# A change to a kernel

A Trainium2 kernel in raw Bass. Each change is traced through the code before it is run; then its result is given, and at the end why.

## The inputs

From the reference program:

~~~python
D_MODEL = 1024
BATCH = 1
SEQ = 256
DEPTH = 2
M_HEADS = 4
M_HEAD_DIM = 128
M_WIDTH = M_HEADS * M_HEAD_DIM
M_CONV = 4
M_CHUNK = 128
M_INIT = -1e30
ROPE_DIM = 64
ROPE_THETA = 10000.0
S_HEADS = 8
S_HEAD_DIM = ROPE_DIM
S_WIDTH = S_HEADS * S_HEAD_DIM
S_KV_RANK = 256
IDX_HEADS = 4
IDX_DIM = ROPE_DIM
IDX_TOPK_MAX = 256
S_QBLOCK = 64
DA_HEADS = 4
DA_HEAD_DIM = ROPE_DIM
DA_V_DIM = 2 * DA_HEAD_DIM
DA_WIDTH = DA_HEADS * DA_V_DIM
DA_QBLOCK = 128
N_BRANCH = 3
BRANCH_WIDTH = 512
FF_DIM = ((8 * D_MODEL + 3 * 256 - 1) // (3 * 256)) * 256
EPS = 1e-6
_SEG_SIZES = (
    2 * M_WIDTH,
    M_WIDTH,
    M_WIDTH,
    2 * M_HEADS,
    S_WIDTH,
    S_KV_RANK,
    IDX_HEADS * IDX_DIM,
    IDX_DIM,
    IDX_HEADS,
    2 * DA_HEADS * DA_HEAD_DIM,
    2 * DA_HEADS * DA_HEAD_DIM,
    DA_WIDTH,
    N_BRANCH * D_MODEL,
)
IN_COLS = sum(_SEG_SIZES)
RET_HEADS = 4
RET_QK_DIM = D_MODEL // RET_HEADS
RET_V_DIM = 2 * RET_QK_DIM
RET_V_TOTAL = RET_HEADS * RET_V_DIM
def setup_inputs(seed=0):
    out = dict(first_inputs(seed))
    for name, value in second_inputs(seed + 1).items():
        if name != "x":
            out[name + "_2"] = value
    return out
def setup_inputs(seed=0):
    import zlib
    import numpy as np
    out = dict(_drawn_inputs(seed))
    spreads = {}
    factors = {'b_gate': 2.691,
     'dsa_kv_norm_g': 3.349,
     'dsa_q_norm_g': 3.19,
     'dsa_k_norm_g': 8.0,
     'norm_ffn0_2': 3.4,
     'norm_final_2': 22.844,
     'norm_mix0_2': 4.488,
     'norm_mix1_2': 8.0,
     'norm_ffn1_2': 64.0}
    for name, (base, spread) in spreads.items():
        noise = np.random.default_rng([zlib.crc32(name.encode()), seed]).standard_normal(out[name].shape)
        drawn = base * np.exp(spread * noise) if base else spread * noise
        out[name] = __import__('jax').numpy.asarray(drawn.astype(out[name].dtype))
    for name, factor in factors.items():
        out[name] = (out[name] * factor).astype(out[name].dtype)
    return out
~~~

## The kernel

This version passes the check below. Parts that the changes do not touch are left out, as marked.

~~~python
import math
from contextlib import ExitStack
import numpy as np
import concourse.bass as bass
from concourse import mybir
F32 = mybir.dt.float32
F32R = mybir.dt.float32r
I32 = mybir.dt.int32
ALU = mybir.AluOpType
ACT = mybir.ActivationFunctionType
AX = mybir.AxisListType
P = 128
D = 1024
KT = D // P
SEQ = 256
TT = SEQ // P
DEPTH = 2
HALF = 512
# ... lines 19 to 31 left out
RH = 4
D_FF = 3584
NE = 8
# ... lines 35 to 40 stand in the diff
EXPERT_SPLIT = NE * (4 * GROUPS + 2 * len(DOWN_SPLIT))
ZF = TT * (IN_COLS - C_O)
# ... lines 43 to 55 left out
G_MIX0, G_FFN0, G_MIX1, G_FFN1, G_CW2 = 126, 134, 142, 150, 158
G_ROWS = 182
class Signal:
    def __init__(self, name, sem):
        self.name, self.sem = name, sem
        self.marked, self.seen = 0, {}
    def tick(self, n=1):
        self.marked += n
        return n
class Engine:
    def __init__(self, eng, name, points):
        self.eng, self.name = eng, name
        self.points, self.at_point = points, {}
    def next(self, sig, n=1):
        sig.seen[self.name] = sig.seen.get(self.name, 0) + n
        return sig.seen[self.name]
    def latest(self, sig):
        return sig.marked
    def point(self, name, sig):
        i = self.at_point[name, sig.name] = self.at_point.get((name, sig.name), -1) + 1
        return self.points[name][i][sig.name]
def build(nc, a, out):
    ctx = ExitStack()
    with ctx:
        def sb(name, shape, dt=F32):
            return ctx.enter_context(nc.sbuf_tensor(name, shape, dt))
        def signal(name):
            return Signal(name, ctx.enter_context(nc.semaphore(name)))
        const = sb("const", [P, K_COLS])
        gcol = sb("gcol", [P, G_ROWS])
        qk_gain = sb("qk_gain", [P, 4, DEPTH, HD])
        gateb = sb("gateb", [M_HEADS, DEPTH * 2])
        bgate = sb("bgate", [DEPTH * 6, HALF])
# ... lines 89 to 101 stand in the diff
        fin_g = ybuf[:, K2_COLS:K2_COLS + D]
        tmp = sb("tmp", [P, 4, HALF])
        msel = sb("msel", [P, 384])
        rowf = ybuf[0:M_HEADS, 4 * SEQ:12 * SEQ].rearrange("p (r t) -> p r t", t=SEQ)
        xsum = sb("xsum", [P, 4, TT])
        hsum = sb("hsum", [P, 4, 80])
# ... lines 108 to 116 left out
        cz = sb("causal2", [P, SEQ])
        top8 = sb("top8", [P, 8])
        rt = sb("rt", [P, 12, TT, NE])
        cmp = sb("cmp", [P, 2, NE * NE])
# ... lines 121 to 126 stand in the diff
            z = mx("z", [P, ZF])
            v_ext = mx("v_ext", [P, TT, M_HEADS, M_DH + 1])
            CP = KT * (SEQ + 3)
            qkbuf = mx("qkbuf", [P, CP + KT * SEQ])
# ... lines 131 to 133 left out
            pbuf = mx("pbuf", [P, 6, HALF])
# ... lines 135 to 138 left out
        with ExitStack() as ffns:
            def fx(name, shape, dt=F32R):
# ... lines 141 to 160 stand in the diff
        putT = ckvT
        ysb = xnT[:, :, :].rearrange("p (s k) t -> p s (k t)", s=2)
        R_LOGIT, R_RANK, R_M0, R_M1, R_TMP, R_MASK, R_GATE, R_SLOT = range(8)
        hb = tmp[:, 0:2, :]
        sg = tmp[:, 2:4, :]
        loaded = [signal(f"weights_loaded{i}") for i in range(RING)]
        params = signal("params_loaded")
        stored = signal("stored")
        used = signal("weights_used")
        for_act = signal("bank_for_act")
        for_dve = signal("bank_for_dve")
        act_freed = signal("act_emptied")
# ... lines 173 to 178 stand in the diff
        act_step = signal("act_step")
        dve_step = signal("dve_step")
# ... lines 181 to 185 left out
        xs_act = signal("xs_by_act")
        xs_dve = signal("xs_by_dve")
# ... lines 188 to 200 left out
        sig_act = signal("sigmoids")
        mrg_dve = signal("merged")
# ... lines 203 to 211 stand in the diff
        pick_dve = signal("pick_ready")
        late = signal("second_tables_loaded")
# ... lines 214 to 219 stand in the diff
            return w[r * 256:(r + 1) * 256, :].rearrange("(k p) c -> p k c", p=P)
        def place(n, shape):
            k, c = shape
            return ring[:, n % RING, 0:k * c].rearrange("p (k c) -> p k c", k=k)
        gates_after = dict(z=2, kv=2, mlstm=0, dsa=1, diff=1)
# ... lines 225 to 230 stand in the diff
        z_chunks = [(C_V, 512), (C_O, 512)] + [(C_SQ + 438 * i, 438) for i in range(6)]
        g_chunks = [(C_G + 512 * i, 512) for i in range(6)]
# ... lines 233 to 236 left out
        block = ctx.enter_context(nc.Block())
        @block.tensor
        def _(eng):
# ... lines 240 to 246 stand in the diff
            def take(shape):
                n = issued[0]
                issued[0] += 1
                eng.wait_ge(loaded[n % RING].sem, 16 * (n // RING + 1))
                return place(n, shape)
            def take_split(shape):
                issued[0] += 1
                n_split[0] += 1
                unit_of_split.append(issued[0] - 1)
# ... lines 256 to 261 stand in the diff
            def fill(pool):
                i = turn.get(pool, 0)
                turn[pool] = i + 1
                b = pool[i % len(pool)]
                free_bank(b)
                return b
            def hand(ins, b, who):
                sig, banks = (for_act, act_banks) if who == "act" else (for_dve, dve_banks)
                ins.then_inc(sig.sem, sig.tick())
                banks.append(b)
                last[b] = [(act_freed if who == "act" else dve_freed, sig.marked)]
            ALL = tuple(range(8))
            LOW = (0, 1, 2, 3)
            def mm(o, l, r, first, final, **kw):
                return nc.tensor.matmul(o, l, r, start=first, stop=final, **kw)
            def point(name):
                points.setdefault(name, []).append(
                    {act_freed.name: for_act.marked, dve_freed.name: for_dve.marked})
            def read(ins, units):
                if ins is not None:
                    ins.then_inc(used.sem, used.tick())
# ... lines 283 to 287 left out
            def mm3(o, l, r, first, final):
                mm(o, l(0), r(0), first, False)
                mm(o, l(0), r(1), False, False)
                return mm(o, l(1), r(0), False, final)
            def transposes(src_of, n_src, who, pool=ALL, rows=P):
                b = fill(pool)
                for i in range(n_src):
                    ins = nc.tensor.transpose(bank[b][:, i * P:i * P + rows], src_of(i), ident[0:rows, 0:rows])
                hand(ins, b, who)
                last_bank[0] = b
            def norm_transposes():
                eng.wait_ge(xs_act.sem, pe.next(xs_act))
                eng.wait_ge(xs_dve.sem, pe.next(xs_dve))
                for kp in range(4):
                    transposes(lambda i: xs[:, i % 2, (2 * kp + i // 2) * P:(2 * kp + i // 2 + 1) * P], 4,
                               "act" if kp % 2 == 0 else "dve")
            def give_low(b):
                last[b].append((x_low, x_low.marked + x_low.tick()))
                low_banks.append(b)
            def ffn_input():
                eng.wait_ge(xs_act.sem, pe.next(xs_act))
                eng.wait_ge(xs_dve.sem, pe.next(xs_dve))
                for kp in range(4):
                    transposes(lambda i: xs[:, i % 2, (2 * kp + i // 2) * P:(2 * kp + i // 2 + 1) * P], 4, "act")
# ... lines 312 to 317 stand in the diff
                eng.wait_ge(dve_freed.sem, pe.point("xnT", dve_freed))
            def token_major(w_views, n, lhs, ntile, who, pool=ALL, bias=None):
                for tt in range(TT):
                    b = fill(pool)
# ... lines 322 to 332 left out
            def chunk(n, who, bias=None):
                views = [take((4, n)), take((4, n))]
                token_major(views, n, xn_tile, KT, lambda tt: who, bias=bias)
                read_by(for_act, 2)
            def feature_major(who, tiles=4):
                views = [take((4, 512)), take((4, 512))]
                for fp in range(2):
                    b = fill(ALL)
                    for f in range(2):
                        for k in range(KT):
                            c = (2 * fp + f) * P
                            ins = mm(bank[b][:, f * SEQ:(f + 1) * SEQ], views[k // 4][:, k % 4, c:c + P],
                                     xnT[:, k, :], k == 0, k == KT - 1)
                    hand(ins, b, who)
                read_by(for_act if who == "act" else for_dve, 2)
            def to_x(lhs, ntile, units):
                bs = [fill(ALL) for _ in range(4)]
# ... lines 350 to 371 left out
            def gate_or_up(n, who, big=None):
                b = [fill(LOW), fill(LOW)]
                shape = (4, 512) if n == 512 else (8, 256)
# ... lines 375 to 403 left out
            def down_split(n, first, ends, big=None):
# ... lines 405 to 417 left out
                if ends:
                    who = "dve" if big is None else "act"
# ... lines 420 to 453 left out
            def layer(li):
# ... lines 455 to 512 left out
                for which in (0, 2):
# ... lines 514 to 521 left out
                    if which == 0:
# ... lines 523 to 528 left out
                        for j in range(6):
                            tt, _, hs = score_bank(j)
# ... lines 531 to 584 left out
            def mlstm():
# ... lines 586 to 593 left out
                eng.wait_ge(act_freed.sem, pe.point("z", act_freed))
# ... lines 595 to 608 left out
                for h in range(4):
                    eng.wait_ge(dve_freed.sem, pe.point("weights", dve_freed))
# ... lines 611 to 614 left out
                    hand(ins, b, "dve")
                eng.wait_ge(yb_dve.sem, pe.next(yb_dve))
                for half in range(2):
# ... lines 618 to 666 stand in the diff
            for tt in range(TT):
                for k in range(KT):
                    ins = mm(bank[b][:, tt * NE:(tt + 1) * NE], xn_tile(k, tt), w_rt[:, k, :], k == 0, k == KT - 1)
# ... lines 670 to 681 left out
            eng.wait_ge(dve_freed.sem, pe.point("slots", dve_freed))
            def tokens(e):
                return eng.value_load(cnt[0:1, e:e + 1], min_val=0, max_val=SEQ)
            def gather(big):
                eng.wait_ge(pick_dve.sem, pe.next(pick_dve))
                for pair in ((0, 1), (2, 3)):
                    bs = [fill(LOW) for _ in pair]
# ... lines 689 to 758 left out
        def _(eng):
# ... lines 760 to 762 left out
            def A(out, in_, func, **kw):
                return nc.scalar.activation(out, in_, func, **kw)
            def take():
                eng.wait_ge(for_act.sem, act.next(for_act))
                nth[0] += 1
                return bank[act_banks[nth[0] - 1]]
            def copy(dst, n=HALF, view=None, scale=1.0):
                b = take()
                ins = A(dst, b[:, 0:n] if view is None else view(b), ACT.Copy, scale=scale)
                return ins.then_inc(act_freed.sem, act_freed.tick())
            def roots(o, i):
                eng.wait_ge(mean_sq.sem, act.next(mean_sq))
                A(o, i, ACT.Sqrt).then_inc(root.sem, root.tick())
            def evac_features(gain, dst, pairs):
                for kp in pairs:
                    b = take()
                    for j in range(2):
                        k = 2 * kp + j
                        g = 1.0 if gain is None else gcol[:, gain + k:gain + k + 1]
                        ins = A(dst[:, k, :], b[:, j * SEQ:(j + 1) * SEQ], ACT.Copy, scale=g)
                    ins.then_inc(act_freed.sem, act_freed.tick())
            def norm_root():
                if points_x[0]:
                    eng.wait_ge(dve_freed.sem, act.point("x", dve_freed))
                points_x[0] = True
                for tt in range(TT):
# ... lines 789 to 802 stand in the diff
                A(xs[:, 1, :], x[:, 1, :], ACT.Copy, scale=xsum[:, 3, 1:2]).then_inc(xs_act.sem, xs_act.tick())
                if evacuate is None:
                    evac_features(gain, xnT, (0, 2))
                else:
                    evacuate(gain)
            nth_split = [len(unit_of_split) - EXPERT_SPLIT]
            def expert_high(units):
                for _ in range(units):
# ... lines 811 to 813 left out
                    eng.wait_ge(arrived.sem, 16 * (n // RING + 1))
                    sig, value = split_read[m - SPLITS]
                    eng.wait_ge(sig.sem, value)
                    A(split[:, m % SPLITS, 0, :], ring[:, n % RING, :], ACT.Copy).then_inc(high_act.sem, high_act.tick())
            def gated(n):
                for tt in (1, 0):
                    b = take()
                    ins = A(sg[:, tt, 0:n], b[:, 0:n], ACT.Silu)
                    ins.then_inc(act_freed.sem, act_freed.tick())
# ... lines 823 to 851 left out
            def layer(li):
# ... lines 853 to 919 left out
                for half in range(2):
# ... lines 921 to 923 left out
                    ins.then_inc(act_freed.sem, act_freed.tick())
                gates(len(left))
                eng.wait_ge(act_freed.sem, act.latest(act_freed))
                for tt in range(TT):
                    A(zc(tt, C_G, 3 * D), zc(tt, C_G, 3 * D), ACT.Sigmoid).then_inc(sig_act.sem, sig_act.tick())
# ... lines 929 to 933 left out
            eng.wait_ge(lam_dve.sem, act.next(lam_dve))
# ... lines 935 to 964 stand in the diff
            A(rt2[:, 3, :], rt2[:, 2, :], ACT.Exp).then_inc(exp2_act.sem, exp2_act.tick())
            expert_high(2)
            highs(G_FFN1)
# ... lines 968 to 970 left out
        def _(eng):
            dve = Engine(eng, "dve", points)
            V = nc.vector
            nth, nth_low, nth_split = [0], [0], [0]
            dense_splits = len(unit_of_split) - EXPERT_SPLIT
            def take():
                eng.wait_ge(for_dve.sem, dve.next(for_dve))
                nth[0] += 1
                return bank[dve_banks[nth[0] - 1]]
            def then(ins):
                ins.then_inc(dve_step.sem, dve_step.tick())
                eng.wait_ge(dve_step.sem, dve.latest(dve_step))
            def emptied(ins):
                ins.then_inc(dve_freed.sem, dve_freed.tick())
                eng.wait_ge(dve_freed.sem, dve.latest(dve_freed))
            def bc(ap, n):
                return ap.unsqueeze(len(ap.shape)).broadcast_to([*ap.shape, n])
            def mean_squares(o, i, n):
                V.tensor_scalar(o, i, 1.0 / n, EPS, ALU.mult, ALU.add).then_inc(mean_sq.sem, mean_sq.tick())
# ... lines 990 to 992 left out
            def norm_inverse():
# ... lines 994 to 997 left out
                eng.wait_ge(rstd_dve.sem, dve.latest(rstd_dve))
            def evac_features(gain):
                for kp in (1, 3):
# ... lines 1001 to 1008 left out
                    ins.then_inc(dve_freed.sem, dve_freed.tick())
            def norm(gain, evacuate=None):
                norm_inverse()
                V.tensor_scalar(xs[:, 0, :], x[:, 0, :], xsum[:, 3, 0:1], None,
                                ALU.mult).then_inc(xs_dve.sem, xs_dve.tick())
                (evacuate or evac_features)(gain)
# ... lines 1015 to 1029 stand in the diff
                for _ in range(units):
                    n, m = unit_of_split[nth_split[0]], nth_split[0]
# ... lines 1032 to 1034 left out
                    else:
                        eng.wait_ge(high_act.sem, m - dense_splits + 1)
# ... lines 1037 to 1042 stand in the diff
                        b = take()
                        o = x[:, tt, h * HALF:(h + 1) * HALF]
                        ins = V.tensor_tensor(o, b[:, :], o, ALU.add)
                        ins.then_inc(dve_freed.sem, dve_freed.tick())
                eng.wait_ge(dve_freed.sem, dve.latest(dve_freed))
            def hidden_product(n):
                eng.wait_ge(act_freed.sem, dve.point("gate", act_freed))
                for tt in (1, 0):
                    b = take()
                    ins = V.tensor_tensor(hb[:, tt, 0:n], b[:, 0:n], sg[:, tt, 0:n], ALU.mult)
                    ins.then_inc(dve_freed.sem, dve_freed.tick())
            def hidden_lows(n):
                eng.wait_ge(act_freed.sem, dve.point("turned", act_freed))
                for tt in (1, 0):
# ... lines 1057 to 1060 left out
                    V.tensor_tensor(parts[:, 1, f, c], b[:, 0:n].rearrange("p (f t) -> p f t", t=P),
                                    parts[:, 0, f, c].bitcast(F32),
                                    ALU.subtract).then_inc(hidden_low.sem, 1)
# ... lines 1064 to 1114 left out
            def rope(src, nh, tt, inverse, gain, dst=None, done=None):
# ... lines 1116 to 1129 left out
                sig = done or dve_step
# ... lines 1131 to 1152 left out
            def mlstm_rows(li):
# ... lines 1154 to 1161 left out
                f, i, B, cm = rowf[:, 1, :], rowf[:, 0, :], rowf[:, 3, :], rowf[:, 4, :]
# ... lines 1163 to 1304 left out
                eng.wait_ge(act_freed.sem, dve.point("kv", act_freed))
# ... lines 1306 to 1365 left out
            V.memset(cz[:, 0:P], 0.0)
# ... lines 1367 to 1375 stand in the diff
                u = [tmp[:, j, 0:SEQ] for j in range(4)]
                V.tensor_tensor(u[0], t1, c, ALU.mult)
# ... lines 1378 to 1422 stand in the diff
            r = [rt[:, i, :, :] for i in range(12)]
            emptied(V.tensor_copy(r[R_LOGIT], b[:, 0:16].rearrange("p (t e) -> p t e", t=TT)))
# ... lines 1425 to 1438 left out
            eng.wait_ge(mask_dve.sem, dve.latest(mask_dve))
# ... lines 1440 to 1442 left out
            V.tensor_tensor(rt2[:, 2, :], rt2[:, 1, :], rt2[:, 0, :], ALU.subtract).then_inc(diff2_dve.sem, diff2_dve.tick())
# ... lines 1444 to 1475 left out
        def _(eng):
            pool = Engine(eng, "pool", points)
            nth_split = [0]
            def weights_high(groups):
                first = nth_split[0]
                for i in range(len(groups) + 1):
                    up, dn = group_units(i, groups)
                    for _ in range(2 * up + dn):
# ... lines 1484 to 1487 left out
                        if m - SPLITS >= first:
                            sig, value = split_read[m - SPLITS]
# ... lines 1490 to 1493 left out
                eng.wait_ge(dve_freed.sem, pool.point("mixed", dve_freed))
                weights_high(groups)
        @block.sync
        def _(eng):
# ... lines 1498 to 1522 left out
            def stream(src, shape):
                nonlocal n
                if n >= RING:
                    sig, value = unit_read[n - RING]
                    eng.wait_ge(sig.sem, value)
                eng.dma_start(place(n, shape), src).then_inc(loaded[n % RING].sem, 16)
                n += 1
# ... lines 1530 to 1535 stand in the diff
            def ffn_stream(groups, wg, wu, wd):
                def part(w, c, width):
# ... lines 1538 to 1570 left out
                ffn_stream(groups1, wgu[:, 0:FF1], wgu[:, FF1:2 * FF1], a["w_down"][li])
# ... lines 1572 to 1583 stand in the diff
            eng.wait_ge(out_dve.sem, sp.next(out_dve))
            eng.dma_start(out.rearrange("b (t p) c -> p (b t) c", p=P), xs[:, :, :]).then_inc(stored.sem, stored.tick(16))
            eng.wait_ge(stored.sem, sp.next(stored, 16))
def tables():
# ... lines 1588 to 1594 left out
    for tt in range(TT):
# ... lines 1596 to 1601 left out
    row, col = np.arange(P)[:, None], np.arange(P)[None, :]
# ... lines 1603 to 1639 left out
~~~

## The check

Each version is built for the chip and then run in the instruction-level simulator with its race detector on. The run must end, and the outputs must be finite and agree with the reference within bounds. A version can fail by a data race, a semaphore race, a deadlock, NaN or inf, wrong values, a read of memory that it has not written, or a refusal by the build. The simulator fills memory that was never written with NaN and refuses most reads of bytes that still belong to an earlier tile.

## Change 1, to the kernel above

~~~diff
--- before.py
+++ after.py
@@ -35,6 +35,7 @@
 UNIT = 2048
 RING = 6
 SPLITS = 4
+HALVES = 4
 PARAMS = 24
 GROUPS = D_FF // HALF
 DOWN_SPLIT = (0, 1, 2, 3, 4, 5, 6)
@@ -89,13 +90,10 @@
         w_if = sb("w_if", [P, DEPTH, KT, 8])
         w_rt = sb("w_rt", [P, KT, NE])
         x = sb("x_resid", [P, TT, D])
-        xs = sb("xs", [P, TT, D])
-        xnT = sb("xnT", [P, KT, SEQ])
         ring = sb("ring", [P, RING, UNIT])
         iqT = sb("iqT", [P, 2, SEQ])
         ikT = sb("ikT", [P, SEQ])
         ckvT = sb("ckvT", [P, 2, SEQ])
-        kv = xs
         ybuf = sb("ybuf", [P, 3 * 4 * SEQ])
         yT = ybuf[:, :].rearrange("p (b f t) -> p b f t", b=3, f=4)
         table2 = ybuf[:, 0:K2_COLS]
@@ -121,6 +119,11 @@
         rt2 = sb("rt2", [P, 6, TT])
         cnt = sb("cnt", [P, NE + 1], I32)
         route = sb("route", [P, 2, TT, NE + 1])
+        with ExitStack() as room:
+            oT_high = room.enter_context(nc.sbuf_tensor("oT_high", [P, 2 * KT, SEQ], F32R))
+        xs = sb("xs", [P, TT, D])
+        xnT = sb("xnT", [P, KT, SEQ])
+        kv = xs
         with ExitStack() as mixers:
             def mx(name, shape):
                 return mixers.enter_context(nc.sbuf_tensor(name, shape, F32))
@@ -141,20 +144,29 @@
                 return ffns.enter_context(nc.sbuf_tensor(name, shape, dt))
             parts = fx("parts", [P, 2, KT + 4, SEQ])
             split = fx("split", [P, SPLITS, 2, UNIT])
+        def overlay(name, skip, shape, dt=F32):
+            with ExitStack() as room:
+                if skip:
+                    room.enter_context(nc.sbuf_tensor(name + "_skip", [P, skip // 4], F32))
+                return room.enter_context(nc.sbuf_tensor(name, shape, dt))
+        K = 1024
+        xparts = overlay("xparts", 0, [P, 2, KT, SEQ], F32R)
+        halves = overlay("halves", 24 * K, [P, HALVES, 2, UNIT // 2], F32R)
+        rw = overlay("ret_weights", 16 * K, [P, RH, 384])
+        rg = overlay("ret_gate", 56 * K, [P, RH, TT, HALF])
+        oT_low = overlay("oT_low", 56 * K, [P, 2 * KT, SEQ], F32R)
+        rv = overlay("ret_v", 72 * K, [P, TT, 4 * HALF])
+        yparts = overlay("yparts", 56 * K, [P, 2, KT, SEQ], F32R)
+        cC = overlay("conv_c", 72 * K, [P, KT, SEQ])
+        cu = overlay("conv_u", 80 * K, [P, KT, SEQ])
         bank = [ctx.enter_context(nc.psum_tensor(f"bank{i}", [P, HALF], F32)) for i in range(8)]
         zt = z[:, :].rearrange("p (t c) -> p t c", t=TT)
         def zc(tt, col, n):
             return zt[:, tt, col - C_O:col - C_O + n]
         ident = const[:, K_ID:K_ID + P]
         ones = const[:, K_ONE:K_ONE + P]
-        qT2 = z[:, 0:4096].rearrange("p (f t) -> p f t", t=SEQ)
-        rv = z[:, 4096:8192].rearrange("p (t c) -> p t c", t=TT)
-        rg = z[:, 8192:12288].rearrange("p (t c) -> p t c", t=TT)
-        oT2 = qT2
-        cB = z[:, 0:2048].rearrange("p (f t) -> p f t", t=SEQ)
-        cC = z[:, 2048:4096].rearrange("p (f t) -> p f t", t=SEQ)
-        upad = z[:, 4096:4096 + KT * (SEQ + 2)].rearrange("p (f t) -> p f t", t=SEQ + 2)
-        cyT = z[:, 8192:10240].rearrange("p (f t) -> p f t", t=SEQ)
+        rq = xs[:, :, :].rearrange("p s (k t) -> p (s k) t", t=SEQ)
+        rk = xnT
         pick = table2[:, 0:512].rearrange("p (t s) -> p t s", t=TT)
         pickg = table2[:, 512:1024].rearrange("p (t s) -> p t s", t=TT)
         hT = table2[:, 1024:2048].rearrange("p (t f c) -> p t f c", t=2, f=4)
@@ -173,6 +185,8 @@
         dve_freed = signal("dve_emptied")
         high_made = signal("weights_high")
         high_act = signal("expert_weights_high")
+        half_high = signal("half_unit_high")
+        half_low = signal("half_unit_low")
         low_made = signal("weights_low")
         x_low = signal("inputs_low")
         hidden_low = signal("hidden_low")
@@ -203,9 +217,10 @@
         lam_dve = signal("lambda_sums")
         lam_act = signal("lambda_exps")
         ret_dve = signal("retention_rotated")
-        rsilu_act = signal("retention_gate")
         rets_dve = signal("retention_scaled")
         conv2_dve = signal("conv2_out")
+        y_high = signal("conv2_out_high")
+        y_low = signal("conv2_out_low")
         mask_dve = signal("routing_mask")
         diff2_dve = signal("routing_difference")
         exp2_act = signal("routing_exp")
@@ -214,6 +229,7 @@
         out_dve = signal("output_ready")
         low_banks, unit_of_split = [], []
         act_banks, dve_banks, points, unit_read, split_read = [], [], {}, [], []
+        unit_of_half, half_read, half_free = [], [], []
         def unit_k(w, col, n, kh):
             return w[kh * HALF:(kh + 1) * HALF, col:col + n].rearrange("(k p) c -> p k c", p=P)
         def unit_r(w, r):
@@ -225,6 +241,13 @@
         def place_split(m, shape):
             k, c = shape
             return [split[:, m % SPLITS, i, 0:k * c].rearrange("p (k c) -> p k c", k=k) for i in range(2)]
+        def half_of(n, j, by_column):
+            if by_column:
+                return place(n, (KT, 256))[:, :, j * P:(j + 1) * P]
+            return ring[:, n % RING, j * (UNIT // 2):(j + 1) * (UNIT // 2)]
+        def place_half(h, by_column):
+            whole = [halves[:, h % HALVES, i, :] for i in range(2)]
+            return [w.rearrange("p (k c) -> p k c", k=KT) for w in whole] if by_column else whole
         def group_units(i, groups):
             up = (2 if groups[i][1] == HALF else 1) if i < len(groups) else 0
             return up, groups[i - 1][1] // 256 if i else 0
@@ -240,7 +263,9 @@
             pe = Engine(eng, "pe", points)
             issued = [0]
             n_split = [0]
+            n_half = [0]
             hidden_at = [0]
+            inputs_at = [0]
             last = {}
             turn = {}
             last_bank = [None]
@@ -256,6 +281,25 @@
                 unit_read.append((low_made, n_split[0]))
                 eng.wait_ge(low_made.sem, n_split[0])
                 return place_split(n_split[0] - 1, shape)
+            def new_stage():
+                half_free.extend(split_read[max(m for m in range(n_split[0]) if m % SPLITS == h // 2)]
+                                 for h in range(HALVES))
+            def take_half(j, by_column):
+                if j == 0:
+                    issued[0] += 1
+                h = n_half[0]
+                n_half[0] += 1
+                unit_of_half.append((issued[0] - 1, j, by_column))
+                if len(half_free) <= h:
+                    half_free.append(half_read[h - HALVES])
+                if j == 1:
+                    unit_read.append((half_low, h + 1))
+                eng.wait_ge(half_low.sem, h + 1)
+                return place_half(h, by_column)
+            def half_done(ins=None, sig=None):
+                if ins is not None:
+                    ins.then_inc(used.sem, used.tick())
+                half_read.append((sig or used, (sig or used).marked))
             def free_bank(b):
                 for sig, token in last.pop(b, []):
                     eng.wait_ge(sig.sem, token)
@@ -312,6 +356,60 @@
                     point("input")
                     give_low(last_bank[0])
                 eng.wait_ge(x_low.sem, x_low.marked)
+            def input_split():
+                eng.wait_ge(xs_act.sem, pe.next(xs_act))
+                eng.wait_ge(xs_dve.sem, pe.next(xs_dve))
+                for kp in range(4):
+                    transposes(lambda i: xs[:, i % 2, (2 * kp + i // 2) * P:(2 * kp + i // 2 + 1) * P], 4, "act")
+                    point("input")
+                    give_low(last_bank[0])
+                inputs_at[0] = x_low.marked - 3
+            def input_ready(k):
+                if inputs_at[0] and k % 2 == 0:
+                    eng.wait_ge(x_low.sem, inputs_at[0] + k // 2)
+                if k == KT - 1:
+                    inputs_at[0] = 0
+            def feature_split(who):
+                b = fill(ALL)
+                for f in range(2):
+                    w = take_half(f, True)
+                    for k in range(KT):
+                        input_ready(k)
+                        ins = mm3(bank[b][:, f * SEQ:(f + 1) * SEQ], lambda i: w[i][:, k, :],
+                                  lambda i: xparts[:, i, k, :], k == 0, k == KT - 1)
+                    if f == 0:
+                        half_done(ins)
+                hand(ins, b, who)
+                half_done(sig=for_act if who == "act" else for_dve)
+            def chunk_split(who):
+                b = [fill(ALL) for _ in range(TT)]
+                for k2 in range(KT // 2):
+                    w = [v.rearrange("p (k c) -> p k c", k=2) for v in take_half(k2 % 2, False)]
+                    ins = [mm3(bank[b[tt]][:, :], lambda i: xparts[:, i, k, tt * P:(tt + 1) * P],
+                               lambda i: w[i][:, k % 2, :], k == 0, k == KT - 1)
+                           for tt in range(TT) for k in (2 * k2, 2 * k2 + 1)]
+                    if k2 < KT // 2 - 1:
+                        half_done(ins[-1])
+                hand(ins[1], b[0], who)
+                hand(ins[3], b[1], who)
+                half_done(sig=for_act)
+            def to_x_split(lhs, ntile, ready):
+                bs = [fill(ALL) for _ in range(4)]
+                for k in range(ntile):
+                    ready(k)
+                    w = take_half(k % 2, False)
+                    for tt in range(TT):
+                        for h in range(2):
+                            ins = mm3(bank[bs[2 * tt + h]][:, :], lambda i: lhs(i, k, tt),
+                                      lambda i: w[i][:, h * HALF:(h + 1) * HALF], k == 0, k == ntile - 1)
+                            if k == ntile - 1:
+                                hand(ins, bs[2 * tt + h], "dve")
+                    if k < ntile - 1:
+                        half_done(ins)
+                    else:
+                        half_done(sig=for_dve)
+                point("x")
+                point("mixed")
             def xnT_wait():
                 point("xnT")
                 eng.wait_ge(act_freed.sem, pe.point("xnT", act_freed))
@@ -618,49 +716,65 @@
                     transposes(lambda i: yb[:, i % 2, (2 * half + i // 2) * P:(2 * half + i // 2 + 1) * P], 4, "act")
             for li in range(DEPTH):
                 layer(li)
-            norm_transposes()
-            xnT_wait()
-            for _ in range(4):
-                feature_major("dve")
+            new_stage()
+            input_split()
             for _ in range(8):
-                chunk(512, "act")
-            point("ret_v")
+                feature_split("dve")
+            chunk_split("act")
             eng.wait_ge(ret_dve.sem, pe.next(ret_dve, 8))
             for h in range(RH):
                 b = fill(ALL)
                 for o, s, t0, n in ((0, 0, 0, SEQ), (SEQ, 1, P, P)):
                     for k in range(2):
-                        ins = mm(bank[b][:, o:o + n], qT2[:, 8 + 2 * h + k, s * P:(s + 1) * P],
-                                 qT2[:, 2 * h + k, t0:t0 + n], k == 0, k == 1)
+                        ins = mm(bank[b][:, o:o + n], rk[:, 2 * h + k, s * P:(s + 1) * P],
+                                 rq[:, 2 * h + k, t0:t0 + n], k == 0, k == 1)
                 hand(ins, b, "dve")
                 point("ret_w")
+            for _ in range(3):
+                chunk_split("act")
+            point("ret_v")
+            chunk_split("act")
+            point("ret_g")
             eng.wait_ge(act_freed.sem, pe.point("ret_v", act_freed))
             for h in range(RH):
                 eng.wait_ge(dve_freed.sem, pe.point("ret_w", dve_freed))
                 b = fill(ALL)
-                ins = mm(bank[b][:, :], pbuf[:, h, 0:P], rv[:, 0, h * HALF:(h + 1) * HALF], True, True)
+                ins = mm(bank[b][:, :], rw[:, h, 0:P], rv[:, 0, h * HALF:(h + 1) * HALF], True, True)
                 hand(ins, b, "act")
                 b = fill(ALL)
-                mm(bank[b][:, :], pbuf[:, h, P:SEQ], rv[:, 0, h * HALF:(h + 1) * HALF], True, False)
-                ins = mm(bank[b][:, :], pbuf[:, h, SEQ:384], rv[:, 1, h * HALF:(h + 1) * HALF], False, True)
+                mm(bank[b][:, :], rw[:, h, P:SEQ], rv[:, 0, h * HALF:(h + 1) * HALF], True, False)
+                ins = mm(bank[b][:, :], rw[:, h, SEQ:384], rv[:, 1, h * HALF:(h + 1) * HALF], False, True)
                 hand(ins, b, "act")
             point("ret_o")
-            eng.wait_ge(rets_dve.sem, pe.next(rets_dve))
-            for fp in range(8):
-                transposes(lambda i: rv[:, i % 2, (2 * fp + i // 2) * P:(2 * fp + i // 2 + 1) * P], 4, "act")
-            point("ret_oT")
-            eng.wait_ge(act_freed.sem, pe.point("ret_oT", act_freed))
-            to_x(lambda k, tt: oT2[:, k, tt * P:(tt + 1) * P], 16, 8)
+            def turn_o(h):
+                eng.wait_ge(rets_dve.sem, pe.next(rets_dve))
+                for fp in (2 * h, 2 * h + 1):
+                    transposes(lambda i: rv[:, i % 2, (2 * fp + i // 2) * P:(2 * fp + i // 2 + 1) * P], 4, "act")
+                    point("input")
+                    give_low(last_bank[0])
+            for h in range(1, RH):
+                chunk_split("act")
+                point("ret_g")
+                turn_o(h - 1)
+            o_at = x_low.marked - 2 * (RH - 1) + 1
+            def o_ready(k):
+                if k == 4:
+                    turn_o(RH - 1)
+                if k % 2 == 0:
+                    eng.wait_ge(x_low.sem, o_at + k // 2)
+            to_x_split(lambda i, k, tt: (oT_high, oT_low)[i][:, k, tt * P:(tt + 1) * P], 2 * KT, o_ready)
             ffn_input()
             ffn(groups2)
-            norm_transposes()
-            xnT_wait()
-            for part, who in (("C", "act"), ("h", "dve"), ("B", "act")):
-                for _ in range(2):
-                    feature_major(who)
-                point("conv2 " + part)
-            eng.wait_ge(conv2_dve.sem, pe.next(conv2_dve))
-            to_x(lambda k, tt: cyT[:, k, tt * P:(tt + 1) * P], KT, 4)
+            new_stage()
+            input_split()
+            for part, who in (("C", "act"), ("h", "dve"), ("B", "dve")):
+                for _ in range(4):
+                    feature_split(who)
+                    point("conv2 " + part)
+            def y_ready(k):
+                if k % 2 == 0:
+                    eng.wait_ge(y_low.sem, k // 2 + 1)
+            to_x_split(lambda i, k, tt: yparts[:, i, k, tt * P:(tt + 1) * P], KT, y_ready)
             norm_transposes()
             xnT_wait()
             b = fill(ALL)
@@ -789,14 +903,28 @@
                     ins = A(xs[:, tt, :], x[:, tt, :], ACT.Square, accum_out=xsum[:, 0, tt:tt + 1])
                 ins.then_inc(squares.sem, squares.tick())
                 roots(xsum[:, 2, :], xsum[:, 1, :])
-            def highs(gain):
+            def highs(gain, dst=parts):
                 for kp in range(4):
                     b = take()
                     for j in range(2):
                         k = 2 * kp + j
-                        ins = A(parts[:, 0, k, :], b[:, j * SEQ:(j + 1) * SEQ], ACT.Copy,
+                        ins = A(dst[:, 0, k, :], b[:, j * SEQ:(j + 1) * SEQ], ACT.Copy,
                                 scale=gcol[:, gain + k:gain + k + 1])
                     ins.then_inc(act_freed.sem, act_freed.tick())
+            nth_half = [0]
+            def half_highs(count):
+                for _ in range(count):
+                    h = nth_half[0]
+                    nth_half[0] += 1
+                    n, j, by_column = unit_of_half[h]
+                    eng.wait_ge(loaded[n % RING].sem, 16 * (n // RING + 1))
+                    sig, value = half_free[h]
+                    eng.wait_ge(sig.sem, value)
+                    A(place_half(h, by_column)[0], half_of(n, j, by_column),
+                      ACT.Copy).then_inc(half_high.sem, half_high.tick())
+            def input_highs(gain):
+                half_highs(2)
+                highs(gain, xparts)
             def norm(gain, evacuate=None):
                 norm_root()
                 eng.wait_ge(rstd_dve.sem, act.next(rstd_dve))
@@ -935,30 +1063,54 @@
             A(lam[:, 1, :], lam[:, 0, :], ACT.Exp).then_inc(lam_act.sem, lam_act.tick())
             for li in range(DEPTH):
                 layer(li)
-            norm(G_MIX0)
-            for c in range(8):
-                dst = rv if c < 4 else rg
-                for tt in range(TT):
-                    copy(dst[:, tt, (c % 4) * HALF:(c % 4 + 1) * HALF])
-            eng.wait_ge(act_freed.sem, act.latest(act_freed))
-            for tt in range(TT):
-                ins = A(rg[:, tt, :], rg[:, tt, :], ACT.Silu)
-            ins.then_inc(rsilu_act.sem, rsilu_act.tick())
+            half_highs(2)
+            norm(G_MIX0, input_highs)
+            half_highs(16)
+            def v_or_g(dst, func):
+                half_highs(4)
+                for tt in range(TT):
+                    b = take()
+                    ins = A(dst(tt), b[:, :], func)
+                    ins.then_inc(act_freed.sem, act_freed.tick())
+            def o_highs():
+                for _ in range(2):
+                    b = take()
+                    fp = nth_o[0]
+                    nth_o[0] += 1
+                    A(oT_high[:, 2 * fp:2 * fp + 2, :].rearrange("p f t -> p (f t)"), b[:, :],
+                      ACT.Copy).then_inc(act_freed.sem, act_freed.tick())
+            nth_o = [0]
+            for h in range(RH):
+                v_or_g(lambda tt: rv[:, tt, h * HALF:(h + 1) * HALF], ACT.Copy)
+            v_or_g(lambda tt: rg[:, 0, tt, :], ACT.Silu)
             for h in range(RH):
                 bs = [take(), take()]
                 for tt in range(TT):
                     A(rv[:, tt, h * HALF:(h + 1) * HALF], bs[tt][:, :], ACT.Copy)
-                    ins = A(tmp[:, tt, :], bs[tt][:, :], ACT.Square, accum_out=hsum[:, 0, tt * 4 + h:tt * 4 + h + 1])
+                    ins = A(tmp[:, tt, :], bs[tt][:, :], ACT.Square, accum_out=hsum[:, 0, 2 * h + tt:2 * h + tt + 1])
                     ins.then_inc(act_freed.sem, act_freed.tick())
                 eng.wait_ge(act_freed.sem, act.latest(act_freed))
             roots(hsum[:, 2, 0:8], hsum[:, 1, 0:8])
-            evac_features(None, oT2, range(8))
+            for h in range(1, RH):
+                v_or_g(lambda tt: rg[:, h, tt, :], ACT.Silu)
+                o_highs()
+            half_highs(4)
+            o_highs()
+            half_highs(8)
             norm(G_FFN0, highs)
             ffn_act(groups2)
-            norm(G_MIX1)
-            for dst in (cC, cB):
-                for c in range(4):
-                    copy(dst[:, 2 * c:2 * c + 2, :].rearrange("p f t -> p (f t)"))
+            half_highs(2)
+            norm(G_MIX1, input_highs)
+            for c in range(4):
+                half_highs(2)
+                copy(cC[:, 2 * c:2 * c + 2, :].rearrange("p f t -> p (f t)"))
+            half_highs(8)
+            for c in range(4):
+                half_highs(2)
+                eng.wait_ge(conv2_dve.sem, act.next(conv2_dve))
+                A(yparts[:, 0, 2 * c:2 * c + 2, :], cC[:, 2 * c:2 * c + 2, :],
+                  ACT.Copy).then_inc(y_high.sem, y_high.tick())
+            half_highs(4)
             norm(G_FFN1)
             expert_high(2)
             eng.wait_ge(diff2_dve.sem, act.next(diff2_dve))
@@ -1015,15 +1167,15 @@
             def first_lows(gain):
                 weights_low(1)
                 lows(gain)
-            def lows(gain):
+            def lows(gain, dst=parts):
                 for kp in range(4):
                     eng.wait_ge(act_freed.sem, dve.point("input", act_freed))
                     b = bank[low_banks[nth_low[0]]]
                     nth_low[0] += 1
                     for j in range(2):
                         k = 2 * kp + j
-                        ins = V.scalar_tensor_tensor(parts[:, 1, k, :], b[:, j * SEQ:(j + 1) * SEQ],
-                                                     gcol[:, gain + k:gain + k + 1], parts[:, 0, k, :].bitcast(F32),
+                        ins = V.scalar_tensor_tensor(dst[:, 1, k, :], b[:, j * SEQ:(j + 1) * SEQ],
+                                                     gcol[:, gain + k:gain + k + 1], dst[:, 0, k, :].bitcast(F32),
                                                      ALU.mult, ALU.subtract)
                     ins.then_inc(x_low.sem, 1)
             def weights_low(units):
@@ -1037,6 +1189,20 @@
                     V.tensor_tensor(split[:, m % SPLITS, 1, :], ring[:, n % RING, :],
                                     split[:, m % SPLITS, 0, :].bitcast(F32),
                                     ALU.subtract).then_inc(low_made.sem, low_made.tick())
+            nth_half = [0]
+            def half_lows(count):
+                for _ in range(count):
+                    h = nth_half[0]
+                    nth_half[0] += 1
+                    n, j, by_column = unit_of_half[h]
+                    high, low = place_half(h, by_column)
+                    eng.wait_ge(half_high.sem, h + 1)
+                    V.tensor_tensor(low, half_of(n, j, by_column), high.bitcast(F32),
+                                    ALU.subtract).then_inc(half_low.sem, half_low.tick())
+            def input_lows(gain):
+                half_lows(2)
+                lows(gain, xparts)
+                half_lows(2)
             def add_to_x(tiles=(0, 1)):
                 for tt in tiles:
                     for h in range(2):
@@ -1367,9 +1533,10 @@
             then(V.tensor_copy(cz[:, P:SEQ], const[:, K_DIAG:K_DIAG + P]))
             for li in range(DEPTH):
                 layer(li)
-            norm(G_MIX0)
+            norm(G_MIX0, input_lows)
             eng.wait_ge(late.sem, dve.next(late, 32))
             for i in range(8):
+                half_lows(1)
                 b = take()
                 t1, t2 = b[:, 0:SEQ], b[:, SEQ:HALF]
                 c, s = table2[:, K_COSR:K_COSR + SEQ], table2[:, K_SINR:K_SINR + SEQ]
@@ -1378,45 +1545,76 @@
                 V.tensor_tensor(u[1], t2, s, ALU.mult)
                 V.tensor_tensor(u[2], t1, s, ALU.mult)
                 emptied(V.tensor_tensor(u[3], t2, c, ALU.mult))
-                V.tensor_tensor(qT2[:, 2 * i, :], u[0], u[1], ALU.subtract)
-                V.tensor_tensor(qT2[:, 2 * i + 1, :], u[2], u[3], ALU.add).then_inc(ret_dve.sem, ret_dve.tick())
+                o = (rq, rk)[i // RH]
+                f = 2 * (i % RH)
+                V.tensor_tensor(o[:, f, :], u[0], u[1], ALU.subtract)
+                V.tensor_tensor(o[:, f + 1, :], u[2], u[3], ALU.add).then_inc(ret_dve.sem, ret_dve.tick())
                 eng.wait_ge(ret_dve.sem, dve.latest(ret_dve))
+                half_lows(1)
+            half_lows(4)
             for h in range(RH):
                 b = take()
                 d = table2[:, K_DECAY + h * 384:K_DECAY + (h + 1) * 384]
-                ins = V.tensor_tensor(pbuf[:, h, 0:384], b[:, 0:384], d, ALU.mult)
+                ins = V.tensor_tensor(rw[:, h, :], b[:, 0:384], d, ALU.mult)
                 ins.then_inc(dve_freed.sem, dve_freed.tick())
+            half_lows(16)
             eng.wait_ge(act_freed.sem, dve.point("ret_o", act_freed))
             mean_squares(hsum[:, 1, 0:8], hsum[:, 0, 0:8], HALF)
             then(inverse_root(hsum, slice(0, 8)))
-            eng.wait_ge(rsilu_act.sem, dve.next(rsilu_act))
-            for tt in range(TT):
-                for h in range(RH):
+            def gate_o(h):
+                eng.wait_ge(act_freed.sem, dve.point("ret_g", act_freed))
+                for tt in range(TT):
                     o = rv[:, tt, h * HALF:(h + 1) * HALF]
-                    ins = V.scalar_tensor_tensor(o, o, hsum[:, 3, tt * 4 + h:tt * 4 + h + 1], rg[:, tt, h * HALF:(h + 1) * HALF],
-                                                 ALU.mult, ALU.mult)
-            ins.then_inc(rets_dve.sem, rets_dve.tick())
+                    ins = V.scalar_tensor_tensor(o, o, hsum[:, 3, 2 * h + tt:2 * h + tt + 1],
+                                                 rg[:, h, tt, :], ALU.mult, ALU.mult)
+                ins.then_inc(rets_dve.sem, rets_dve.tick())
+            def o_lows(h):
+                for fp in (2 * h, 2 * h + 1):
+                    eng.wait_ge(act_freed.sem, dve.point("input", act_freed))
+                    b = bank[low_banks[nth_low[0]]]
+                    nth_low[0] += 1
+                    f = slice(2 * fp, 2 * fp + 2)
+                    V.tensor_tensor(oT_low[:, f, :].rearrange("p f t -> p (f t)"), b[:, :],
+                                    oT_high[:, f, :].rearrange("p f t -> p (f t)").bitcast(F32),
+                                    ALU.subtract).then_inc(x_low.sem, 1)
+            for h in range(1, RH):
+                gate_o(h - 1)
+                half_lows(4)
+                o_lows(h - 1)
+            gate_o(RH - 1)
+            half_lows(4)
+            o_lows(RH - 1)
+            half_lows(8)
             add_to_x()
             norm(G_FFN0, first_lows)
             ffn_dve(groups2)
             add_to_x((1, 0))
-            norm(G_MIX1)
-            V.memset(upad[:, :, 0:2], 0.0)
-            eng.wait_ge(act_freed.sem, dve.point("conv2 C", act_freed))
+            norm(G_MIX1, input_lows)
+            half_lows(8)
             for c in range(4):
+                half_lows(1)
                 b = take()
-                ins = V.tensor_tensor(upad[:, 2 * c:2 * c + 2, 2:SEQ + 2], b[:, :].rearrange("p (f t) -> p f t", f=2),
-                                      cC[:, 2 * c:2 * c + 2, :], ALU.mult)
-                ins.then_inc(dve_freed.sem, dve_freed.tick())
-            eng.wait_ge(dve_freed.sem, dve.latest(dve_freed))
-            for f in range(KT):
-                w = [gcol[:, G_CW2 + j * KT + f:G_CW2 + j * KT + f + 1] for j in range(3)]
-                o = cyT[:, f, :]
-                then(V.tensor_scalar(o, upad[:, f, 0:SEQ], w[0], None, ALU.mult))
-                for j in (1, 2):
-                    then(V.scalar_tensor_tensor(o, upad[:, f, j:j + SEQ], w[j], o, ALU.mult, ALU.add))
-            eng.wait_ge(act_freed.sem, dve.point("conv2 B", act_freed))
-            V.tensor_tensor(cyT, cyT, cB, ALU.mult).then_inc(conv2_dve.sem, conv2_dve.tick())
+                eng.wait_ge(act_freed.sem, dve.point("conv2 C", act_freed))
+                pair = slice(2 * c, 2 * c + 2)
+                emptied(V.tensor_tensor(cu[:, pair, :], b[:, :].rearrange("p (f t) -> p f t", f=2), cC[:, pair, :],
+                                        ALU.mult))
+                for f in (2 * c, 2 * c + 1):
+                    w = [gcol[:, G_CW2 + j * KT + f:G_CW2 + j * KT + f + 1] for j in range(3)]
+                    then(V.tensor_scalar(cC[:, f, :], cu[:, f, :], w[2], None, ALU.mult))
+                    for j in (1, 0):
+                        o = cC[:, f, 2 - j:SEQ]
+                        then(V.scalar_tensor_tensor(o, cu[:, f, 0:SEQ - 2 + j], w[j], o, ALU.mult, ALU.add))
+                half_lows(1)
+            for c in range(4):
+                pair = slice(2 * c, 2 * c + 2)
+                b = take()
+                V.tensor_tensor(cC[:, pair, :], b[:, :].rearrange("p (f t) -> p f t", f=2), cC[:, pair, :],
+                                ALU.mult).then_inc(conv2_dve.sem, conv2_dve.tick())
+                half_lows(2)
+                eng.wait_ge(y_high.sem, c + 1)
+                V.tensor_tensor(yparts[:, 1, pair, :], cC[:, pair, :], yparts[:, 0, pair, :].bitcast(F32),
+                                ALU.subtract).then_inc(y_low.sem, y_low.tick())
+            half_lows(4)
             add_to_x()
             norm(G_FFN1)
             b = take()
@@ -1530,6 +1728,9 @@
             def columns(w, col, width=512):
                 for kh in range(2):
                     stream(unit_k(w, col, width, kh), (4, width))
+            def pairs_of(w, col, count):
+                for i in range(count):
+                    stream(w[:, col + 256 * i:col + 256 * (i + 1)].rearrange("(k p) c -> p k c", p=P), (8, 256))
             def rows_of(w, count, first=0):
                 for r in range(first, first + count):
                     stream(unit_r(w, r), (2, 1024))
@@ -1572,12 +1773,13 @@
             eng.wait_ge(mrg_dve.sem, DEPTH)
             eng.dma_start(table2, a["tables2"]).then_inc(late.sem, late.tick(16))
             eng.dma_start(fin_g, a["norm_final_2"].partition_broadcast(P)).then_inc(late.sem, late.tick(16))
-            for c in range(12):
+            pairs_of(a["ret_w_in_2"], 0, 8)
+            for c in range(4, 12):
                 columns(a["ret_w_in_2"], 512 * c)
             rows_of(a["ret_w_out_2"], 8)
             ffn_stream(groups2, a["ffn_w_gate_2"], a["ffn_w_up_2"], a["ffn_w_down_2"])
-            for c in (2, 3, 4, 5, 0, 1):
-                columns(a["conv_w_in_2"], 512 * c)
+            for col in (D, 2 * D, 0):
+                pairs_of(a["conv_w_in_2"], col, 4)
             rows_of(a["conv_w_out_2"], 4)
             for e in range(NE):
                 ffn_stream(groups2, a["moe_w_gate_2"][e], a["moe_w_up_2"][e], a["moe_w_down_2"][e])
~~~

### Trace

1. The diff, in order.
- `HALVES = 4`; `xs`, `xnT` and `kv` move below `route`, over the freed room of `oT_high`.
- `overlay` places `xparts`, `halves`, `rw`, `rg`, `oT_low`, `rv`, `yparts`, `cC` and `cu` over `parts`/`split`; the `z` views go, and `rq`/`rk` become views of `xs`/`xnT`.
- Semaphores `half_high`, `half_low`, `y_high`, `y_low` are added and `rsilu_act` is removed. Lists `unit_of_half`, `half_read`, `half_free` are added.
- PE: `new_stage`, `take_half`, `half_done`, `input_split`, `feature_split`, `chunk_split`, `to_x_split`; the retention and conv stages are rewritten.
- ACT: `half_highs`, `input_highs`, `v_or_g`, `o_highs`, and a new conv sequence with `y_high`.
- DVE: `half_lows`, `input_lows`, `gate_o`, `o_lows`, a new conv, and the B product signalled by `conv2_dve`.
- SP: `pairs_of`, with new stream orders.

2. Bytes of the overlays per partition. `parts` is 2*12*256*4 = 24 KiB and `split` is 64 KiB, at 24..88. `xparts` is 0..16, `rw` 16..22, `halves` 24..56, `rg`, `oT_low` and `yparts` 56..72, `rv` 72..88, `cC` 72..80, `cu` 80..88. Nothing passes 88. `oT_high` is 16 KiB, exactly `xs` + `xnT` at 8 KiB each. There is no net growth, so no space question.

3. Do `oT_low` and `rg` collide? `rg[:, h]` is 4 KiB at 56+4h, and `oT_low[:, 4h:4h+4]` is 4 KiB at the same place. DVE reads `rg[:, h]` in `gate_o(h)`. `o_lows(h)` waits on the "input" point, whose transposes waited for `rets_dve` from that same `gate_o(h)`. The write follows the read; closed.

4. Does `oT_high` overwrite `rq`/`rk` too soon? ACT writes it after `take()` of banks that PE handed from `turn_o`. PE issues those transposes after the score matmuls, and the Trainium skill's TensorE page states that MATMULs start and complete in program order. Closed. The later `xs` write by `norm_root` waits on point "x", behind every `to_x_split` matmul.

5. Half slots. Halves 0,1 lie in split slot 0 and 2,3 in slot 1; `new_stage` picks `m % SPLITS == h // 2`, which agrees. Retention uses 8*2 + 8*4 + 16 = 64 halves, divisible by 4, so the conv stage starts at slot 0 and `half_free` has length 64 when it is extended. ACT: 2+2+16+16+4+12+4+8 = 64. DVE: 4+16+4+16+12+4+8 = 64. Conv: PE 24+8 = 32; ACT 2+2+8+8+8+4 = 32; DVE 4+8+8+8+4 = 32. The counts agree.

6. Unit shapes. `pairs_of` gives (8,256), cut by column into 128 each. `columns` gives (4,512), cut into two k tiles per half. `rows_of` gives (2,1024), one k tile per half. Retention streams columns 0..2047 by pairs, then chunks 4..11 (four v, four gate), which is PE's order of `chunk_split`. The conv order D, 2D, 0 is C, h, B.

7. Is there a cycle in retention? On the first trip, halves 0..3 are free after `split_read`. `feature_split` 0 needs `half_low` 1 and 2, made in `input_lows` before `lows`. Half 4 needs `half_read[0]`, reached without DVE's bank read. On the middle trip i=7, DVE subtracts half 18, freed by half 14's `used`. At the tail, halves 52..55 need `to_x_split` k=0..3, which need only `o_at` and `o_at+1`, given by `turn_o(0)`. At k=4 `turn_o(3)` waits for the fourth `rets_dve`, which `gate_o(3)` gives before DVE waits for half 52. `turn_o(3)` fills two banks beyond the four open ones of eight. No cycle.

8. Readiness of the other retention waits. `ret_v` is recorded after four v chunks, before the gate chunk. `ret_g` is recorded four times and read by `gate_o(0..3)`. `rv` columns of head h are overwritten after `bs = [take(), take()]`, so after both products of that head. `hsum` uses `2 * h + tt` in writer and reader. All close.

9. Conv halves. DVE holds 12 lows before the h loop, 20 after it, and 28 after the B loop. B features use halves 16..23 and the last product uses 24..31. ACT's 20,21 need B0's reads only; its wait on `conv2_dve` follows them. DVE raises `conv2_dve` before `half_lows(2)` and `y_high`. No cycle in the half counts.

10. Bank release, per DVE take. `hand` does `for_dve` `sig.tick()` and records `last[b] = [(... dve_freed, sig.marked)]`; `point` records `dve_freed.name: for_dve.marked`. So each bank handed to "dve" has to bring one `dve_freed` increment.
- The retention rotation uses `emptied(...)`: one each.
- Scores use `ins.then_inc(dve_freed.sem, dve_freed.tick())`: one each.
- The conv h loop uses `emptied(...)`: one each.
- `add_to_x`: one each.
- The conv B loop does `b = take()`, then `V.tensor_tensor(cC[:, pair, :], b[:, :]..., ALU.mult).then_inc(conv2_dve.sem, conv2_dve.tick())`. There is no `dve_freed`.

11. Is that B read released some other way? PE hands B with `("B", "dve")`, four features, so `for_dve.marked` rises by 4. Between there and `add_to_x`, DVE increments `half_low`, `conv2_dve` and `y_low` only; none is `dve_freed`. In the removed code B went to "act" and its copies incremented `act_freed`, so the balance was lost with this change.

12. Follow with numbers. Let `for_dve` = `dve_freed` = D when the conv stage starts. After h both reach D+4. After B, `for_dve` is D+8 and `dve_freed` is D+4. Eight banks rotate in groups of four: input on one set, C on the other, h on the first, B on the other, `to_x_split` on the first. Its `fill` therefore waits on h's tokens, up to D+4, which are met. It hands four banks, taking `for_dve` to D+12, and `point("x")` records D+12. DVE's `add_to_x` waits on `for_dve`, runs, and brings `dve_freed` to D+8, where its own `dve.latest` wait is met.

13. ACT then enters `norm(G_FFN1)`. `norm_root` waits `act.point("x", dve_freed)`, which is D+12. The semaphore stands at D+8. Could DVE add four more? Its next call is `norm(G_FFN1)`, whose `norm_inverse` depends on the squares that ACT issues after that wait (its body is left out, but the xs scaling after it needs `xsum` from ACT's roots). PE stands in `norm_transposes` on `xs_act`, which ACT raises later still. No engine moves again.

14. Could an earlier surplus in left-out lines hide the deficit? Bank tokens are exact counts, so a surplus would release banks before they were read in a passing kernel; the printed takes are one for one. This wait lies on every schedule.

15. Weighing. Space, overlays, half rotation and stream order close. One fault remains, certain on every schedule: four B banks taken without `dve_freed`, leaving ACT at the next norm four counts short. No wrong value can reach an output first, since the run stops before the router. The forecast is a hang.

Verdict before the run: it deadlocks (chance of passing: 3 in 100).

### Result

The version deadlocked.

~~~text
DeadlockException: Deadlock detected!
simulate(): machine quiescent with 27 timeline(s) still parked — deadlock:
  core 0 I-19773: parked on SemWait { wait: SyncWait { sync_type: semaphore, id: 112, ant_name: Some("dve_emptied"), wait_mode: sem_ge_imm, wait_value: Some(189), wait_reg: None }, receive_overhead_ns: 8 }
  core 0 I-23643: parked on SemWait { wait: SyncWait { sync_type: semaphore, id: 123, ant_name: Some("squares_summed"), wait_mode: sem_ge_imm, wait_value: Some(8), wait_reg: None }, receive_overhead_ns: 7 }
[cut]
~~~

## Trying a fix

Steps 10 to 13 found it. `dve_emptied` 189 fits step 13's D+12 wait of `norm_root`; `squares_summed` 8 fits the eighth norm, likely DVE's wait. The message is cut. Each B product must raise `dve_freed`; ACT can wait for its "conv2 B" point.

~~~diff
--- before.py
+++ after.py
@@ -1108,5 +1108,5 @@
             for c in range(4):
                 half_highs(2)
-                eng.wait_ge(conv2_dve.sem, act.next(conv2_dve))
+                eng.wait_ge(dve_freed.sem, act.point("conv2 B", dve_freed))
                 A(yparts[:, 0, 2 * c:2 * c + 2, :], cC[:, 2 * c:2 * c + 2, :],
                   ACT.Copy).then_inc(y_high.sem, y_high.tick())
@@ -1610,5 +1610,5 @@
                 b = take()
                 V.tensor_tensor(cC[:, pair, :], b[:, :].rearrange("p (f t) -> p f t", f=2), cC[:, pair, :],
-                                ALU.mult).then_inc(conv2_dve.sem, conv2_dve.tick())
+                                ALU.mult).then_inc(dve_freed.sem, dve_freed.tick())
                 half_lows(2)
                 eng.wait_ge(y_high.sem, c + 1)
~~~

Each B bank now returns one `dve_freed`, so `add_to_x` reaches D+12. PE records "conv2 B" after each of four features, giving ACT D+5 to D+8. DVE waits for `y_high` before its next product, so later increments follow ACT's wait, and its low subtraction follows the product. The unused semaphore costs no new space. The router and experts have not run in this version; a race or wrong value hidden there is the main risk. Chance of passing: 85 in 100.

The patched version passed the check.

The run confirms that the bank count balances with both lines changed and that the outputs agree; neither edit was tested alone, and nothing was run on a chip. The patch cures the fault: ACT's copy still follows the same B product, with no overlap given up. `conv2_dve` is left without a printed user, so its declaration could go. Reading `squares_summed` as DVE's wait guessed at the left-out body of `norm_inverse`.

## Why change 1 failed

The deciding rule is in the code: `hand` and `point` both record the count of `for_dve` as the value that `dve_freed` must reach, so a bank handed to "dve" needs one `dve_freed` increment. Before the change, B went to "act", and those copies raised `act_freed`. A chip would hang too: the wait can never be met, and the Trainium skill's page on debugging hangs lists unsatisfiable semaphore waits as a cause.

The trace in hindsight. The forecast of a hang was right. Steps 10 to 13 decided it and hold: they match DVE's takes with `dve_freed` increments and carry the deficit to ACT's `norm_root`. If D+12 is 189, D is 177 and the semaphore stops at D+8 = 185, a value the message does not print. The half counts recount to 64 and 32 on PE, ACT and DVE, and the overlays end at 88 KiB. Step 7 calls `i=7` the middle trip of the rotation loop; it is the last of the eight, though half 18 and its release by half 14 are right for it. Steps 13 and 14 rested partly on left-out lines: the body of `norm_inverse` and earlier DVE takes. The pass of the patched version bears out the count, and no second fault showed behind the first.

To carry over. When a PSUM bank's consumer moves from one engine to another, check that the new consumer's instruction raises the semaphore that `hand` and `point` count for that engine, rather than only a signal made for the data it produces.
